# A change to a kernel

A Trainium2 kernel in Tile. Each change is traced through the code before it is run; then its result is given, and at the end why.

## The inputs

From the reference program:

~~~python
D_MODEL = 1024
BATCH = 1
SEQ = 512
DEPTH = 2
GRID_W = 64
CTX_LEN = 256
HEAD_DIM = 64
NA_HEADS = D_MODEL // 2 // HEAD_DIM
NA_WIN_ROWS = 8
NA_WIN_COLS = 16
DIFF_HEAD_DIM = 64
DIFF_V_DIM = 2 * DIFF_HEAD_DIM
DIFF_HEADS = D_MODEL // 2 // DIFF_V_DIM
NA_WIDTH = NA_HEADS * HEAD_DIM
DIFF_QK_WIDTH = DIFF_HEADS * 2 * DIFF_HEAD_DIM
DIFF_V_WIDTH = DIFF_HEADS * DIFF_V_DIM
ATTN_IN_WIDTH = 3 * NA_WIDTH + 2 * DIFF_QK_WIDTH + DIFF_V_WIDTH
ATTN_OUT_WIDTH = NA_WIDTH + DIFF_V_WIDTH
ATTN_SPLITS = [NA_WIDTH, 2 * NA_WIDTH, 3 * NA_WIDTH,
               3 * NA_WIDTH + DIFF_QK_WIDTH, 3 * NA_WIDTH + 2 * DIFF_QK_WIDTH]
CONV_WIDTH = 3
D_FF = 2816
ROPE_THETA = 10000.0
ATTN_BLOCK = 128
N_MOD = 9
N_ATTN_LAYERS = (DEPTH + 1) // 2
N_CONV_LAYERS = DEPTH // 2
EPS = 1e-6
NEG_INF = -1e30
kernel_name = "hybrid_natten_diffattn_shortconv_macaron_dit"
_drawn_inputs = setup_inputs
def setup_inputs(seed: int = 0) -> dict:
    key = jax.random.key(seed)
    ks = jax.random.split(key, 20)
    nrm = lambda k, shape, s: jax.random.normal(k, shape, jnp.float32) * s
    D = D_MODEL
    return {
        "x": nrm(ks[0], (BATCH, SEQ, D), 1.0),
        "c": nrm(ks[1], (BATCH, D), 1.0),
        "ctx": nrm(ks[2], (BATCH, CTX_LEN, D), 1.0),
        "c_ctx": nrm(ks[3], (D,), 1.0),
        "mod_w": nrm(ks[4], (DEPTH, D, N_MOD * D), D ** -0.5),
        "mod_b": nrm(ks[5], (DEPTH, N_MOD * D), 0.01),
        "norm_g": 1.0 + nrm(ks[6], (DEPTH, 3, D), 0.1),
        "ffn_w_gate": nrm(ks[7], (DEPTH, 2, D, D_FF), D ** -0.5),
        "ffn_w_up": nrm(ks[8], (DEPTH, 2, D, D_FF), D ** -0.5),
        "ffn_w_down": nrm(ks[9], (DEPTH, 2, D_FF, D), D_FF ** -0.5),
        "attn_w_in": nrm(ks[10], (N_ATTN_LAYERS, D, ATTN_IN_WIDTH), D ** -0.5),
        "attn_w_out": nrm(ks[11], (N_ATTN_LAYERS, ATTN_OUT_WIDTH, D), ATTN_OUT_WIDTH ** -0.5),
        "na_rpb": nrm(ks[12], (N_ATTN_LAYERS, NA_HEADS, 2 * NA_WIN_ROWS - 1, 2 * NA_WIN_COLS - 1), 0.2),
        "diff_lambda": nrm(ks[13], (N_ATTN_LAYERS, 4, DIFF_HEAD_DIM), 0.1),
        "diff_subln_g": 1.0 + nrm(ks[14], (N_ATTN_LAYERS, DIFF_V_DIM), 0.1),
        "conv_w_in": nrm(ks[15], (N_CONV_LAYERS, D, 3 * D), D ** -0.5),
        "conv_w_out": nrm(ks[16], (N_CONV_LAYERS, D, D), D ** -0.5),
        "conv_w": nrm(ks[17], (N_CONV_LAYERS, CONV_WIDTH, D), CONV_WIDTH ** -0.5),
        "final_g": 1.0 + nrm(ks[18], (D,), 0.1),
    }
def setup_inputs(seed=0):
    import zlib
    import numpy as np
    out = dict(_drawn_inputs(seed))
    spreads = {}
    factors = {'na_rpb': 4.622, 'diff_lambda': 8.0}
    for name, (base, spread) in spreads.items():
        noise = np.random.default_rng([zlib.crc32(name.encode()), seed]).standard_normal(out[name].shape)
        drawn = base * np.exp(spread * noise) if base else spread * noise
        out[name] = __import__('jax').numpy.asarray(drawn.astype(out[name].dtype))
    for name, factor in factors.items():
        out[name] = (out[name] * factor).astype(out[name].dtype)
    return out
~~~

## The kernel

This version passes the check below.

~~~python
import math
import numpy as np
import concourse.bass as bass
import concourse.tile as tile
from concourse import mybir
from concourse.masks import make_identity
F32 = mybir.dt.float32
F32R = mybir.dt.float32r
AF = mybir.ActivationFunctionType
ALU = mybir.AluOpType
AX = mybir.AxisListType
PSUM = bass.MemoryType.PSUM
P = 128
D = 1024
KD = D // P
N = 512
NC = 256
NT = N + NC
DFF = 2816
NF = DFF // P
ROWS = 8
GRID_W = 64
EPS = 1e-6
LAM_INIT = 0.8 - 0.6 * math.exp(-0.3 * 0)
BLOCKS = [(0, 4), (4, 4), (8, 4), (12, 6), (18, 4)]
BLOCKS0 = [(0, 6), (6, 6), (12, 6), (18, 4)]
SEG_LAT = (0, N)
SEG_CTX = (N, NT)
def build(tc, A, out):
    nc = tc.nc
    from contextlib import ExitStack
    with ExitStack() as es:
        const = es.enter_context(tc.tile_pool(name="const", bufs=1))
        sm = es.enter_context(tc.tile_pool(name="small", bufs=1))
        wp = es.enter_context(tc.tile_pool(name="w", bufs=1))
        dp = es.enter_context(tc.tile_pool(name="data", bufs=1))
        pp = es.enter_context(tc.tile_pool(name="ps", bufs=1, space=PSUM))
        dr = es.enter_context(tc.tile_pool(name="dram", bufs=1, space=bass.MemoryType.DRAM))
        cnt = [0]
        def uid(s):
            cnt[0] += 1
            return f"{s}{cnt[0]}"
        BUFS = {"xn": 16, "h": 12, "P": 4,
                "x": 12, "sc": 2, "pj": 6, "pv": 4, "P1": 4, "aux": 4}
        def dt_(tag, shape=(P, N), dtype=F32):
            return dp.tile(list(shape), dtype, tag=tag, bufs=BUFS[tag], name=uid(tag))
        def tt_(tag, shape=(P, NT), dtype=F32):
            return dp.tile(list(shape), dtype, tag=tag, bufs=BUFS[tag], name=uid(tag))
        def tmp(n):
            if n > 256:
                return dt_("pj")
            return dp.tile([P, 256], F32, tag="nh", bufs=10, name=uid("nh"))
        turn = [0]
        def acc(tag=None):
            if tag is None:
                turn[0] ^= 1
                tag = ("pj", "pv")[turn[0]]
            return pp.tile([P, N], F32, tag=tag, bufs=2, name=uid("acc"))
        def acc2(shape=(P, 2 * N)):
            return pp.tile(list(shape), F32, tag="S", bufs=2, name=uid("S"))
        def small(n, dtype=F32, bufs=1, tag=None):
            t = tag or uid("s")
            return sm.tile([P, n], dtype, tag=t, bufs=bufs, name=uid("sm"))
        wl_eng = [nc.vector]
        def load_w(src, n=1024):
            raw = wp.tile([P, 1024], F32, tag="raw", bufs=2, name=uid("raw"))
            nc.sync.dma_start(raw[:, :n], src)
            hi = wp.tile([P, 1024], F32R, tag="wh", bufs=3, name=uid("wh"))
            lo = wp.tile([P, 1024], F32R, tag="wl", bufs=3, name=uid("wl"))
            nc.scalar.activation(hi[:, :n], raw[:, :n], AF.Copy)
            wl_eng[0].tensor_tensor(lo[:, :n], raw[:, :n], hi[:, :n], op=ALU.subtract)
            return hi, lo
        def split(hi, lo, src, scale=None):
            if scale is None:
                nc.scalar.activation(hi, src, AF.Copy)
                nc.vector.tensor_tensor(lo, src, hi, op=ALU.subtract)
            else:
                nc.scalar.activation(hi, src, AF.Copy, scale=scale)
                nc.vector.scalar_tensor_tensor(lo, src, scale, hi, op0=ALU.mult, op1=ALU.subtract)
        last_mm = [None]
        def after_mm(i):
            tc.add_manual_dep(i.ins, last_mm[0].ins.name,
                              mybir.DependencyInfo(mybir.DependencyClass.NoSync, mybir.DependencyReason.DATA),
                              reason="pace")
        def mm3(outs, w, x, segs, first, last):
            (wh, wl), (xh, xl) = w, x
            for ti, (a, b) in enumerate(((wh, xh), (wh, xl), (wl, xh))):
                for o, (s0, s1) in zip(outs, segs):
                    last_mm[0] = nc.tensor.matmul(o, a, b[:, s0:s1], start=first and ti == 0, stop=last and ti == 2)
        def kslice(w, k):
            return tuple(t[:, k * P:(k + 1) * P] for t in w)
        ident = const.tile([P, P], F32, name="ident")
        make_identity(nc, ident)
        ones = const.tile([P, P], F32, name="ones")
        nc.vector.memset(ones, 1.0)
        epsb = const.tile([P, 1], F32, name="epsb")
        nc.vector.memset(epsb, EPS)
        x = [dt_("x") for _ in range(KD)]
        xc = [dt_("x") for _ in range(KD // 2)]
        XC = [xc[k // 2][:, (k % 2) * NC:(k % 2 + 1) * NC] for k in range(KD)]
        sc = {}
        def load_c(nm):
            sc[nm] = [dt_("sc" if nm == "c" else "pv") for _ in range(2)]
            for h in range(2):
                nc.sync.dma_start(sc[nm][h], A[nm][h * N:(h + 1) * N].partition_broadcast(P))
            for h in range(2):
                nc.scalar.activation(sc[nm][h], sc[nm][h], AF.Silu)
        load_c("c")
        for k in range(KD):
            nc.sync.dma_start(x[k], A["xT"][:, k, :])
        modb = const.tile([P, 144], F32, name="modb")
        nc.sync.dma_start(modb, A["modb"])
        ng = const.tile([P, 56], F32, name="ng")
        nc.sync.dma_start(ng, A["ng"])
        cw = const.tile([P, 24], F32, name="cw")
        subg = const.tile([P, 1], F32, name="subg")
        mod = {}
        def mod_col(l, m, s):
            if (l, m, s) not in mod:
                mod[l, m, s] = small(KD, tag=f"mod{l}{m}{s}")
            return mod[l, m, s]
        def mod_step(l, m, ch, dve, pool=(), paced=True, early=False):
            halves = []
            for h in range(2):
                raw = tt_("h")[:, :N] if early else dt_("aux")
                nc.sync.dma_start(raw, A["modw"][l, m, :, ch, h * N:(h + 1) * N])
                halves.append(raw)
            for s in tuple(dve) + tuple(pool):
                o = mod_col(l, m, s)
                pt = small(4, bufs=6, tag="part")
                for h, raw in enumerate(halves):
                    if s in pool:
                        pr = dt_("P1")
                        nc.gpsimd.tensor_mul(pr, raw, sc[s][h])
                    for q in range(2):
                        c = slice(q * 256, (q + 1) * 256)
                        a = pt[:, 2 * h + q:2 * h + q + 1]
                        if s in pool:
                            junk = small(256, mybir.dt.bfloat16, bufs=2, tag="junkA")
                            nc.scalar.activation(junk, pr[:, c], AF.Copy, accum_out=a)
                        else:
                            junk = small(256, mybir.dt.bfloat16, bufs=2, tag="junk")
                            i = nc.vector.scalar_tensor_tensor(junk, raw[:, c], 1.0, sc[s][h][:, c],
                                                               op0=ALU.mult, op1=ALU.mult, accum_out=a)
                            if paced:
                                after_mm(i)
                nc.vector.tensor_reduce(o[:, ch:ch + 1], pt, axis=AX.X, op=ALU.add)
                c = l * 72 + m * 8 + ch
                nc.vector.tensor_add(o[:, ch:ch + 1], o[:, ch:ch + 1], modb[:, c:c + 1])
        bg = []
        for l, m in [(0, m) for m in (2, 4, 3, 5, 7, 6, 8)] + [(1, m) for m in (1, 0, 2, 4, 3, 5, 7, 6, 8)]:
            for ch in range(KD):
                bg.append((l, m, ch, ("c",), ("c_ctx",) if l == 0 and m <= 4 else ()))
        def background(n):
            for _ in range(n):
                if bg:
                    mod_step(*bg.pop(0))
        def need(l, m):
            while any(b[0] == l and b[1] == m for b in bg):
                mod_step(*bg.pop(0))
        def mod_scale(l, m, i, s="c", out=None, ks=slice(0, KD)):
            o = small(KD, tag=uid("ms")) if out is None else out
            g = ng[:, (3 * l + i) * 8:(3 * l + i) * 8 + 8]
            nc.vector.scalar_tensor_tensor(o[:, ks], mod[l, m, s][:, ks], 1.0, g[:, ks], op0=ALU.add, op1=ALU.mult)
            return o
        def rsqrt(ps, n, width):
            y0 = tmp(n)
            nc.scalar.activation(y0[:, :n], ps, AF.Abs_reciprocal_sqrt, bias=epsb, scale=1.0 / width)
            v = tmp(n)
            nc.vector.tensor_scalar(v[:, :n], ps, -0.5 / width, -0.5 * EPS, op0=ALU.mult, op1=ALU.add)
            w = tmp(n)
            nc.scalar.activation(w[:, :n], y0[:, :n], AF.Square)
            nc.vector.tensor_mul(v[:, :n], v[:, :n], w[:, :n])
            nc.vector.scalar_tensor_tensor(y0[:, :n], v[:, :n], 1.5, y0[:, :n], op0=ALU.add, op1=ALU.mult)
            return y0[:, :n]
        class Norm:
            def __init__(self, n):
                self.n, self.ss, self.k = n, [None, None], 0
            def add(self, xk, pre=False):
                n, i = self.n, self.k // 4
                sq = tmp(n)
                nc.scalar.activation(sq[:, :n], xk, AF.Square)
                if self.ss[i] is None:
                    self.ss[i] = sq
                else:
                    (nc.gpsimd, nc.vector)[i].tensor_add(self.ss[i][:, :n], self.ss[i][:, :n], sq[:, :n])
                self.k += 1
                if pre and self.k == 5:
                    nc.scalar.activation(small(1, tag="pre"), sq[:, 0:1], AF.Abs_reciprocal_sqrt, bias=epsb, scale=0.0)
            def inv(self):
                n = self.n
                ps = acc("pv")
                for i in range(2):
                    nc.tensor.matmul(ps[:, :n], ones, self.ss[i][:, :n], start=i == 0, stop=i == 1)
                return rsqrt(ps[:, :n], n, D)
        def modulate_chunk(k, xk, y, s, b, hi, lo):
            n = xk.shape[-1]
            t = tmp(n)
            nc.vector.scalar_tensor_tensor(t[:, :n], xk, s[:, k:k + 1], y, op0=ALU.mult, op1=ALU.mult)
            if n <= 256 and k % 3 == 2:
                nc.scalar.activation(t[:, :n], t[:, :n], AF.Identity, bias=b[:, k:k + 1])
                nc.scalar.activation(hi, t[:, :n], AF.Copy)
                nc.gpsimd.tensor_tensor(lo, t[:, :n], hi, op=ALU.subtract)
                return
            nc.scalar.activation(hi, t[:, :n], AF.Identity, bias=b[:, k:k + 1])
            nc.vector.scalar_tensor_tensor(lo, t[:, :n], b[:, k:k + 1], hi, op0=ALU.add, op1=ALU.subtract)
        HALVES = [(0, 256), (256, 512)]
        def xseg(d, seg):
            return XC[d] if seg[0] >= N else x[d][:, seg[0]:seg[1]]
        class Entry:
            def __init__(self, l, i, ms, mb, segs):
                self.key, self.segs = (l, i, ms, mb), segs
                self.xn = [None] * KD
                self.norms = [Norm(s1 - s0) for s0, s1 in segs]
                self.y = [None] * len(segs)
                self.s = {}
            def stats(self, si):
                self.y[si] = self.norms[si].inv()
            def chunks(self, si, ks=range(KD)):
                l, i, ms, mb = self.key
                s0, s1 = self.segs[si]
                st = "c_ctx" if s0 >= N else "c"
                if st not in self.s:
                    need(l, ms)
                    need(l, mb)
                    self.s[st] = mod_scale(l, ms, i, st)
                for k in ks:
                    if self.xn[k] is None:
                        self.xn[k] = (tt_("xn", dtype=F32R), tt_("xn", dtype=F32R))
                    hi, lo = self.xn[k]
                    modulate_chunk(k, xseg(k, (s0, s1)), self.y[si], self.s[st], mod[l, mb, st],
                                   hi[:, s0:s1], lo[:, s0:s1])
        class Head:
            def __init__(self, units):
                self.w = [load_w(u[0]) for u in units]
                self.units = units
            def run(self, e, si, ks=range(KD)):
                seg = e.segs[si]
                for k in ks:
                    for w, (_, outs) in zip(self.w, self.units):
                        if seg in outs:
                            mm3([outs[seg]], kslice(w, k), e.xn[k], [seg], k == 0, k == KD - 1)
        def seg_outs(ps, segs):
            return {s: ps[:, s[0]:s[1]] for s in segs}
        def transition(e, down, head):
            n = len(e.segs)
            h = None
            for si in range(n):
                down(si)
                if si >= 1 and si == n - 1:
                    e.chunks(0, range(0, 4))
                e.stats(si)
            e.chunks(0, range(4, KD))
            h = head()
            h.run(e, 0)
            for si in range(1, n):
                e.chunks(si)
                h.run(e, si)
            return h
        class FFN:
            def __init__(self, fi, ctx, gates, bgn):
                self.fi, self.ctx, self.gates, self.bgn = fi, ctx, gates, bgn
                self.segs = [SEG_LAT, SEG_CTX] if ctx else [SEG_LAT]
                self.hs = {}
                self.blocks = BLOCKS if fi else BLOCKS0
            def head(self):
                fi = self.fi
                self.S = [acc2(), acc2()]
                S = self.S
                return Head([(A["wg"][fi, 0], seg_outs(S[0], HALVES)),
                             (A["wu"][fi, 0], {s: S[0][:, N + s[0]:N + s[1]] for s in HALVES}),
                             (A["wg"][fi, 1], seg_outs(S[1], HALVES))])
            def out(self, f, g, u, segs, c0, c1):
                if f not in self.hs:
                    self.hs[f] = (tt_("h", dtype=F32R), tt_("h", dtype=F32R))
                hi, lo = self.hs[f]
                sl = tt_("P")
                for gg, uu, (s0, s1) in zip(g, u, segs):
                    nc.scalar.activation(sl[:, s0:s1], gg, AF.Silu)
                    nc.vector.tensor_mul(sl[:, s0:s1], sl[:, s0:s1], uu)
                split(hi[:, c0:c1], lo[:, c0:c1], sl[:, c0:c1])
                return sl[:, c0:c1]
            def gate_up(self, e, f, segs, halves=False):
                fi = self.fi
                ws = (load_w(A["wg"][fi, f]), load_w(A["wu"][fi, f]))
                g, u = [], []
                for s in segs:
                    if s == SEG_LAT:
                        S = acc2()
                        g.append(S[:, :N])
                        u.append(S[:, N:])
                    else:
                        g.append(acc()[:, :NC])
                        u.append(acc()[:, :NC])
                for w, o in zip(ws, (g, u)):
                    for k in range(KD):
                        mm3(o, kslice(w, k), e.xn[k], segs, k == 0, k == KD - 1)
                if halves:
                    for s0, s1 in HALVES:
                        sl = self.out(f, [g[0][:, s0:s1]], [u[0][:, s0:s1]], [(s0, s1)], s0, s1)
                    if len(segs) > 1:
                        self.out(f, g[1:], u[1:], segs[1:], N, NT)
                else:
                    self.out(f, g, u, segs, segs[0][0], segs[-1][1])
                background(self.bgn)
            def after_head(self, e):
                S = self.S
                self.out(0, [S[0][:, :N]], [S[0][:, N:]], [SEG_LAT], 0, N)
                w = load_w(A["wu"][self.fi, 1])
                for k in range(KD):
                    mm3([S[1][:, N:]], kslice(w, k), e.xn[k], [SEG_LAT], k == 0, k == KD - 1)
                self.out(1, [S[1][:, :N]], [S[1][:, N:]], [SEG_LAT], 0, N)
                background(self.bgn)
            def evict(self, d, seg, ps):
                v = xseg(d, seg)
                g = self.gv[1 if seg[0] >= N else 0]
                nc.vector.scalar_tensor_tensor(v, ps, g[:, d:d + 1], v, op0=ALU.mult, op1=ALU.add)
            def down_src(self, bi, d0):
                f0, nf = self.blocks[bi]
                dpu = 8 // nf
                return A["wd"][self.fi, :, f0 * D + d0 * nf * P:f0 * D + (d0 + dpu) * nf * P], dpu * nf * P
            def down(self, bi):
                f0, nf = self.blocks[bi]
                dpu = 8 // nf
                segs = self.segs
                for d0 in range(0, KD, dpu):
                    w = load_w(*self.down_src(bi, d0))
                    for dd in range(dpu):
                        oo = [acc()[:, :s1 - s0] for s0, s1 in segs]
                        for j in range(nf):
                            mm3(oo, kslice(w, dd * nf + j), self.hs[f0 + j], segs, j == 0, j == nf - 1)
                        for o, s in zip(oo, segs):
                            self.evict(d0 + dd, s, o)
            def body(self, e, first=2):
                for bi, (f0, nf) in enumerate(self.blocks):
                    last = bi == len(self.blocks) - 1
                    for f in range(f0, f0 + nf):
                        if f >= first:
                            self.gate_up(e, f, self.segs, last and f == f0 + nf - 1)
                    if bi == 0:
                        self.gv = self.gates()
                    if not last:
                        self.down(bi)
            def tail(self, e2):
                bi = len(self.blocks) - 1
                f0, nf = self.blocks[bi]
                dpu = 8 // nf
                nu = KD // dpu
                held = {}
                def unit(u):
                    if u not in held:
                        if len(held) == 3:
                            del held[next(iter(held))]
                        held[u] = load_w(*self.down_src(bi, u * dpu))
                    return held[u]
                def down(si):
                    seg = e2.segs[si]
                    for n, u in enumerate(range(nu) if si % 2 == 0 else reversed(range(nu))):
                        w = unit(u)
                        oo = [acc()[:, :seg[1] - seg[0]] for _ in range(dpu)]
                        order = [(j, i) for i in range(dpu) for j in range(nf)]
                        if si == 0 and n == 0:
                            order = [(j, i) for j in range(nf) for i in range(dpu)]
                        for j, i in order:
                            mm3([oo[i]], kslice(w, i * nf + j), self.hs[f0 + j], [seg], j == 0, j == nf - 1)
                            if j == nf - 1:
                                d = u * dpu + i
                                self.evict(d, seg, oo[i])
                                e2.norms[si].add(xseg(d, seg), si == 0)
                return down
        def half_gate(l, m, s="c"):
            o = small(KD, tag=uid("hg"))
            nc.vector.tensor_scalar(o, mod[l, m, s], 0.5, None, op0=ALU.mult)
            return o
        def gates_fn(l, m, ctx):
            def f():
                need(l, m)
                return [half_gate(l, m)] + ([half_gate(l, m, "c_ctx")] if ctx else [])
            return f
        e = Entry(0, 0, 1, 0, [SEG_LAT, SEG_CTX])
        def stats0():
            ps = acc("pv")
            for k in range(KD):
                sq = tt_("P")[:, :N]
                nc.scalar.activation(sq, x[k], AF.Square)
                nc.tensor.matmul(ps, ones, sq, start=k == 0, stop=k == KD - 1)
            e.y[0] = rsqrt(ps, N, D)
        f0 = FFN(0, True, gates_fn(0, 2, True), 0)
        f0.S = [acc2(), acc2()]
        S = f0.S
        units = [(A["wg"][0, 0], {SEG_LAT: S[0][:, :N]}), (A["wu"][0, 0], {SEG_LAT: S[0][:, N:]}),
                 (A["wg"][0, 1], {SEG_LAT: S[1][:, :N]})]
        s0 = small(KD, tag="s0")
        e.s["c"] = s0
        h = None
        stats0()
        for ch in range(KD):
            mod_step(0, 1, ch, ("c",), paced=False, early=True)
            mod_step(0, 0, ch, (), ("c",), paced=False, early=True)
            if ch == 0:
                h = Head(units)
            mod_scale(0, 1, 0, out=s0, ks=slice(ch, ch + 1))
            e.chunks(0, [ch])
            h.run(e, 0, [ch])
        f0.after_head(e)
        load_c("c_ctx")
        for k in range(KD // 2):
            nc.sync.dma_start(xc[k], A["ctxT"][:, k, :])
        for k in range(KD):
            e.norms[1].add(XC[k])
        e.stats(1)
        nc.sync.dma_start(cw, A["convw"])
        nc.sync.dma_start(subg, A["subg"])
        for f in range(2, 6):
            f0.gate_up(e, f, [SEG_LAT])
            for ch in range((f - 2) * 2, (f - 1) * 2):
                mod_step(0, 1, ch, ("c_ctx",), paced=False)
                mod_step(0, 0, ch, (), ("c_ctx",), paced=False)
            if f >= 4:
                background(1)
        e.chunks(1)
        for f in range(6):
            f0.gate_up(e, f, [SEG_CTX])
            background(1)
        f0.bgn = 3
        f0.body(e, 6)
        e = Entry(0, 1, 4, 3, HALVES + [SEG_CTX])
        win = A["win"]
        def head0():
            f = [acc("pj"), acc("pj"), acc("pv")]
            head0.o = ([f[0]], [f[1], f[2][:, :NC]])
            return Head([(win[2, 0], seg_outs(f[0], HALVES)),
                         (win[3, 0], {**seg_outs(f[1], HALVES), SEG_CTX: f[2][:, :NC]})])
        transition(e, f0.tail(e), head0)
        xn = e.xn
        xd = [dr.tile([P, N], F32, name=uid("xd")) for _ in range(KD)]
        for k in range(KD):
            nc.sync.dma_start(xd[k], x[k])
        lamb = dt_("P1")
        nc.sync.dma_start(lamb[:, :256], A["lam"].partition_broadcast(P))
        ld = small(2)
        for i in range(2):
            junk = small(256, mybir.dt.bfloat16, bufs=2, tag="junk")
            nc.vector.scalar_tensor_tensor(junk[:, :64], lamb[:, 128 * i:128 * i + 64], 1.0,
                                           lamb[:, 128 * i + 64:128 * i + 128],
                                           op0=ALU.mult, op1=ALU.mult, accum_out=ld[:, i:i + 1])
        le = small(2)
        nc.scalar.activation(le, ld, AF.Exp)
        nlam = small(1)
        nc.vector.tensor_sub(nlam, le[:, 1:2], le[:, 0:1])
        nc.vector.tensor_scalar(nlam, nlam, -LAM_INIT, None, op0=ALU.add)
        subs = small(1)
        nc.vector.tensor_scalar(subs, subg, 1.0 - LAM_INIT, None, op0=ALU.mult)
        cosT, sinT = dt_("x"), dt_("x")
        nc.sync.dma_start(cosT, A["cos"])
        nc.sync.dma_start(sinT, A["sin"])
        TERMS = ((0, 0), (0, 1), (1, 0))
        wl_eng[0] = nc.gpsimd
        def proj_fm(src, segs, res):
            w = load_w(src)
            o = [acc("pj")[:, :s1 - s0] for s0, s1 in segs]
            for k in range(KD):
                mm3(o, kslice(w, k), xn[k], segs, k == 0, k == KD - 1)
                yield sum(s1 - s0 for s0, s1 in segs) * 3 * 0.00042
            res.extend(o)
        def proj_v(src, res):
            w = [load_w(src[:, i * 1024:(i + 1) * 1024]) for i in range(2)]
            vt = [(tt_("h", (P, 3, 256), F32R), tt_("h", (P, 3, 256), F32R)) for _ in range(2)]
            for t in range(6):
                o = acc("pj")[:, :256]
                for k in range(KD):
                    ws = [q[:, (k % 4) * 256:(k % 4 + 1) * 256] for q in w[k // 4]]
                    xs = [q[:, t * P:(t + 1) * P] for q in xn[k]]
                    for ti, (a, b) in enumerate(((xs[0], ws[0]), (xs[0], ws[1]), (xs[1], ws[0]))):
                        last_mm[0] = nc.tensor.matmul(o, a, b, start=k == 0 and ti == 0, stop=k == KD - 1 and ti == 2)
                    if k % 4 == 3:
                        yield 1.3
                hi, lo = vt[t // 3]
                split(hi[:, t % 3, :], lo[:, t % 3, :], o)
            res.extend((vt[t // 3][0][:, t % 3, :], vt[t // 3][1][:, t % 3, :]) for t in range(6))
        def rope(o, scale):
            q = dt_("pj")
            nc.scalar.activation(q, o, AF.Copy, scale=scale)
            r = dt_("pj")
            nc.vector.stream_shuffle(r, q, [i ^ 1 for i in range(32)])
            nc.vector.tensor_mul(r, r, sinT)
            nc.gpsimd.tensor_mul(q, q, cosT)
            nc.vector.tensor_add(r, r, q)
            return r
        H2 = (slice(0, 64), slice(64, P))
        Q, K, V, done = {}, {}, {}, set()
        def q_parts(q, src, dst, scale):
            qa, ql = q
            for m in range(2):
                for r in (H2[m], H2[1 - m]):
                    if scale is None:
                        nc.scalar.activation(dst(qa[m])[r], src[H2[m]], AF.Copy)
                    else:
                        nc.scalar.activation(dst(qa[m])[r], src[H2[m]], AF.Copy, scale=scale)
                if scale is None:
                    nc.vector.tensor_tensor(dst(ql)[H2[m]], src[H2[m]], dst(qa[m])[H2[m]], op=ALU.subtract)
                else:
                    nc.vector.scalar_tensor_tensor(dst(ql)[H2[m]], src[H2[m]], scale, dst(qa[m])[H2[m]],
                                                   op0=ALU.mult, op1=ALU.subtract)
        def q_out(key, o):
            q = ((dt_("pj", dtype=F32R), dt_("pj", dtype=F32R)), dt_("pj", dtype=F32R))
            if key[0] == "d":
                q_parts(q, rope(o[0], 0.125), lambda z: z, None)
            else:
                ends = lambda z: z.rearrange("p (a b) -> p a b", b=64)
                q_parts(q, ends(o[0])[:, 0:8:7, :], lambda z: ends(z[:, 0:P]), 0.125)
                q_parts(q, o[0][:, 64:448], lambda z: z[:, P:N], 0.125)
            Q[key] = q
        def k_out(key, o):
            k = (tt_("h", dtype=F32R), tt_("h", dtype=F32R))
            src = rope(o[0], 1.0) if key[0] == "d" else o[0]
            for s, (c0, c1) in ((src, SEG_LAT), (o[1], SEG_CTX)):
                for m in range(2):
                    nc.scalar.activation(k[m][H2[m], c0:c1], s[H2[m]], AF.Copy)
                    nc.vector.tensor_tensor(k[m][H2[1 - m], c0:c1], s[H2[m]], k[m][H2[m], c0:c1], op=ALU.subtract)
            K[key] = k
            done.add(key)
        def score(out, key, m, qs, ks):
            (qa, ql), k = Q[key], K[key]
            nc.tensor.matmul(out, qa[m][:, qs], ks(k[m]), start=True, stop=False)
            nc.tensor.matmul(out, ql[H2[m], qs], ks(k[m][H2[m]]), start=False, stop=True)
        def proj_qk(key):
            g = 2 if key[0] == "d" else 0
            o = []
            yield from proj_fm(win[g, key[1]], [SEG_LAT], o)
            q_out(key, o)
            o = []
            yield from proj_fm(win[g + 1, key[1]], [SEG_LAT, SEG_CTX], o)
            k_out(key, o)
        def proj_vh(kind, half):
            o = []
            yield from proj_v(A["wv"][1 if kind == "d" else 0, half], o)
            V[kind, half] = o
            done.add(("v", kind, half))
        outs = {}
        def out_proj(half):
            hl = []
            for j in range(4):
                hi, lo = tt_("xn", dtype=F32R), tt_("xn", dtype=F32R)
                split(hi[:, :N], lo[:, :N], outs[4 * half + j])
                hl.append((hi, lo))
            return hl
        need(0, 5)
        g5 = mod[0, 5, "c"]
        def out_proj_d():
            hl = out_proj(1)
            for d0 in range(0, KD, 2):
                w = load_w(A["wout"][1, d0 // 2])
                for dd in range(2):
                    d = d0 + dd
                    o = acc()
                    for j in range(4):
                        mm3([o], kslice(w, dd * 4 + j), hl[j], [SEG_LAT], j == 0, j == 3)
                        yield 0.65
                    nc.vector.scalar_tensor_tensor(x[d], o, g5[:, d:d + 1], x[d], op0=ALU.mult, op1=ALU.add)
        def reload_x():
            for k in range(KD):
                x[k] = tt_("xn")[:, :N]
                after_mm(nc.sync.dma_start(x[k], xd[k]))
            yield 0.0
        def projections():
            for half in range(2):
                if half:
                    yield from proj_qk(("d", 2))
                yield from proj_vh("d", half)
                yield from proj_qk(("d", 2 * half + 1))
            for half in range(2):
                yield from proj_qk(("n", 2 * half))
                yield from proj_vh("n", half)
                yield from proj_qk(("n", 2 * half + 1))
            yield from reload_x()
        class Diff:
            def __init__(self, h, tp):
                self.h, self.tp = h, tp
                self.needs = [("d", h)]
                self.vneeds = [("v", "d", h // 2)]
            def scores(self):
                h = self.h
                self.pd = []
                for t in (2 * self.tp, 2 * self.tp + 1):
                    st = small(10, bufs=4, tag="dst")
                    p0 = tt_("P")
                    p1 = (dt_("P1"), dt_("P1"))
                    for m in range(2):
                        S = acc2()
                        for s0, s1 in (SEG_LAT, SEG_CTX):
                            score(S[:, s0:s1], ("d", h), m, slice(t * P, (t + 1) * P), lambda z: z[:, s0:s1])
                        nc.vector.tensor_reduce(st[:, m:m + 1], S[:, :NT], axis=AX.X, op=ALU.max, negate=True)
                        if m == 0:
                            nc.scalar.activation(p0, S[:, :NT], AF.Exp, bias=st[:, 0:1], accum_out=st[:, 2:3])
                        else:
                            nc.scalar.activation(p1[0], S[:, :N], AF.Exp, bias=st[:, 1:2], accum_out=st[:, 3:4])
                            nc.scalar.activation(p1[1][:, :NC], S[:, N:NT], AF.Exp, bias=st[:, 1:2], accum_out=st[:, 4:5])
                        yield 0.98
                    nc.vector.tensor_add(st[:, 3:4], st[:, 3:4], st[:, 4:5])
                    nc.vector.reciprocal(st[:, 5:7], st[:, 2:4])
                    nc.vector.tensor_mul(st[:, 7:8], st[:, 6:7], nlam)
                    nc.vector.tensor_scalar(p0, p0, st[:, 5:6], None, op0=ALU.mult)
                    nc.vector.scalar_tensor_tensor(p0[:, :N], p1[0], st[:, 7:8], p0[:, :N], op0=ALU.mult, op1=ALU.add)
                    nc.vector.scalar_tensor_tensor(p0[:, N:], p1[1][:, :NC], st[:, 7:8], p0[:, N:],
                                                   op0=ALU.mult, op1=ALU.add)
                    self.pd.append(p0)
            def values(self):
                h, tp = self.h, self.tp
                v = V["d", h // 2]
                vs = slice((h % 2) * P, (h % 2 + 1) * P)
                o = None
                ps = []
                for c2 in range(4):
                    if c2 < 3:
                        pt = acc("pv")
                        for c in range(2):
                            for t in range(2):
                                nc.tensor.transpose(pt[:, c * 256 + t * P:c * 256 + (t + 1) * P],
                                                    self.pd[t][:, (2 * c2 + c) * P:(2 * c2 + c + 1) * P], ident)
                        p = (dt_("pv", dtype=F32R), dt_("pv", dtype=F32R))
                        split(p[0], p[1], pt)
                        ps.append(p)
                        yield 0.54
                    if c2 == 0:
                        continue
                    if o is None:
                        o = acc("pv")[:, :256]
                    c2 -= 1
                    p = ps[c2]
                    for c in range(2):
                        for ti, (a, b) in enumerate(TERMS):
                            cc = 2 * c2 + c
                            nc.tensor.matmul(o, v[cc][a][:, vs], p[b][:, c * 256:(c + 1) * 256],
                                             start=cc == 0 and ti == 0, stop=cc == 5 and ti == 2)
                    yield 0.66
                if tp == 0:
                    outs[4 + h] = dt_("x")
                r = outs[4 + h][:, tp * 256:(tp + 1) * 256]
                sq = tmp(256)
                nc.scalar.activation(sq[:, :256], o, AF.Square)
                ps = acc("pv")[:, :256]
                nc.tensor.matmul(ps, ones, sq[:, :256], start=True, stop=True)
                y = rsqrt(ps, 256, P)
                nc.vector.scalar_tensor_tensor(r, o, subs, y, op0=ALU.mult, op1=ALU.mult)
                yield 0.43
        def na_bias(h):
            b = dt_("aux")
            nc.gpsimd.memset(b, -1e30)
            wn = A["rpb"][h]
            for a in range(16):
                nc.sync.dma_start(b[a * 8:a * 8 + 8, a * 8:a * 8 + 128], wn[:, 7 * 8:23 * 8])
            for a in range(8):
                nc.sync.dma_start(b[a * 8:a * 8 + 8, 256:384], wn[:, (15 - a) * 8:(31 - a) * 8])
                nc.sync.dma_start(b[64 + a * 8:72 + a * 8, 384:512], wn[:, (7 - a) * 8:(23 - a) * 8])
            return b
        class Na:
            def __init__(self, pr, i):
                self.pr, self.i = pr, i
                self.needs = [("n", pr)]
                self.vneeds = [("v", "n", pr // 2)]
            def scores(self):
                bias = na_bias(2 * self.pr + self.i)
                self.Ps = []
                for tp in range(2):
                    S = acc2((P, 2, N))
                    st = small(8, bufs=4, tag="nst")
                    for j in range(2):
                        t = 2 * tp + j
                        if t == 0:
                            ks = lambda z: z[:, 0:N].rearrange("p (a b) -> p a b", b=P)[:, 0:4:3, :]
                        else:
                            ks = lambda z: z[:, (t - 1) * P:(t + 1) * P]
                        score(S[:, j, 0:256], ("n", self.pr), self.i, slice(t * P, (t + 1) * P), ks)
                        score(S[:, j, 256:512], ("n", self.pr), self.i, slice(t * P, (t + 1) * P), lambda z: z[:, N:NT])
                        bt = bias[:, 256:512] if t == 0 else bias[:, 0:256]
                        nc.vector.tensor_add(S[:, j, 0:256], S[:, j, 0:256], bt)
                        yield 0.65
                    nc.vector.tensor_reduce(st[:, 0:2], S, axis=AX.X, op=ALU.max, negate=True)
                    for j in range(2):
                        pm = dt_("P1") if tp == 0 else tt_("P")[:, :N]
                        nc.scalar.activation(pm, S[:, j, :], AF.Exp, bias=st[:, j:j + 1], accum_out=st[:, 2 + j:3 + j])
                        self.Ps.append(pm)
                    nc.vector.reciprocal(st[:, 4:6], st[:, 2:4])
                    for j in range(2):
                        pm = self.Ps[2 * tp + j]
                        nc.vector.tensor_scalar(pm, pm, st[:, 4 + j:5 + j], None, op0=ALU.mult)
                    yield 0.0
            def values(self):
                Ps, pr = self.Ps, self.pr
                v = V["n", pr // 2]
                vs = slice((pr % 2) * P, (pr % 2 + 1) * P)
                R = slice(self.i * 64, self.i * 64 + 64)
                o = acc("pv")
                def pv(p, c0, n, chunk, dst, first, last):
                    for ti, (a, b) in enumerate(TERMS):
                        rhs = p[b][:, c0:c0 + n]
                        if len(dst.shape) == 3:
                            rhs = rhs.rearrange("p (a b) -> p a b", b=P)
                        nc.tensor.matmul(dst, v[chunk][a][:, vs], rhs, start=first and ti == 0,
                                         stop=last and ti == 2, skip_group_check=True)
                def transposes(step):
                    pt = acc("pv")
                    dsts = []
                    if step < 2:
                        src = [Ps[t][:, 256 + step * P:256 + (step + 1) * P] for t in range(4)]
                        dsts = [(4 + step, 0, N, o)]
                    else:
                        src = []
                        for ci in range(2):
                            c = 2 * (step - 2) + ci
                            if c == 3:
                                src += [Ps[0][:, P:2 * P], Ps[3][:, P:2 * P]]
                                dst = o.rearrange("p (a b) -> p a b", b=P)[:, 0:4:3, :]
                            elif c == 0:
                                src += [Ps[0][:, 0:P], Ps[1][:, 0:P]]
                                dst = o[:, 0:256]
                            else:
                                src += [Ps[c][:, P:2 * P], Ps[c + 1][:, 0:P]]
                                dst = o[:, c * P:(c + 2) * P]
                            dsts.append((c, ci * 256, 256, dst))
                    for i, z in enumerate(src):
                        nc.tensor.transpose(pt[:, i * P:(i + 1) * P], z, ident)
                    p = (dt_("pv", dtype=F32R), dt_("pv", dtype=F32R))
                    split(p[0], p[1], pt)
                    return p, dsts
                prev = None
                for step in range(5):
                    cur = transposes(step) if step < 4 else None
                    if cur:
                        yield 0.54
                    if prev:
                        for i, (c, c0, n, dst) in enumerate(prev[1]):
                            pv(prev[0], c0, n, c, dst, c == 4, c == 3)
                        yield 0.66
                    prev = cur
                if self.i == 0:
                    outs[pr] = dt_("x")
                r = outs[pr]
                nc.scalar.activation(r[R, 64:448], o[R, P:N], AF.Copy)
                nc.scalar.activation(r[R, :].rearrange("p (a b) -> p a b", b=64)[:, 0:8:7, :],
                                     o[R, 0:P].rearrange("p (a b) -> p a b", b=64), AF.Copy)
                if pr == 3 and self.i == 0:
                    done.add("na_late")
        q_out(("d", 0), head0.o[0])
        k_out(("d", 0), head0.o[1])
        units = [Diff(h, tp) for h in range(4) for tp in range(2)] + [Na(pr, i) for pr in range(4) for i in range(2)]
        def alternate(a, b):
            gens = [g for g in (a, b) if g is not None]
            while gens:
                for g in list(gens):
                    try:
                        yield next(g)
                    except StopIteration:
                        gens.remove(g)
        def attention():
            for key in units[0].needs:
                yield key
            yield from units[0].scores()
            for i, u in enumerate(units):
                nxt = units[i + 1] if i + 1 < len(units) else None
                for key in u.vneeds + (nxt.needs if nxt else []):
                    yield key
                yield from alternate(nxt.scores() if nxt else None, u.values())
        stream = projections()
        state = {"left": 120.0, "att": 119.0}
        def advance():
            try:
                c = next(stream)
            except StopIteration:
                return False
            state["left"] -= c
            return True
        debt = 0.0
        for step in attention():
            if isinstance(step, tuple):
                while step not in done:
                    assert advance()
                continue
            ratio = max(state["left"], 0.0) / max(state["att"], 1.0)
            debt += step * ratio
            state["att"] -= step
            before = state["left"]
            while debt > 0:
                if not advance():
                    break
                debt -= before - state["left"]
                before = state["left"]
        while advance():
            pass
        wl_eng[0] = nc.vector
        for _ in out_proj_d():
            pass
        e = Entry(0, 2, 7, 6, HALVES)
        hl = out_proj(0)
        nat = lambda z, s: z.rearrange("p (c r) -> p r c", r=ROWS)[:, s[0] // 64:s[1] // 64, :]
        xold = list(x)
        for d in range(KD):
            x[d] = dt_("x")
        for d0 in range(0, KD, 2):
            w = load_w(A["wout"][0, d0 // 2])
            for dd in range(2):
                d = d0 + dd
                o = acc()
                for j in range(4):
                    mm3([o], kslice(w, dd * 4 + j), hl[j], [SEG_LAT], j == 0, j == 3)
                for si, s in enumerate(HALVES):
                    nc.vector.scalar_tensor_tensor(x[d][:, s[0]:s[1]].rearrange("p (r c) -> p r c", c=GRID_W), nat(o, s),
                                                   g5[:, d:d + 1], nat(xold[d], s), op0=ALU.mult, op1=ALU.add)
                    e.norms[si].add(x[d][:, s[0]:s[1]], si == 0)
        f1 = FFN(1, False, gates_fn(0, 8, False), 2)
        transition(e, lambda si: None, f1.head)
        f1.after_head(e)
        f1.body(e)
        e2 = Entry(1, 0, 1, 0, HALVES)
        f2 = FFN(2, False, gates_fn(1, 2, False), 2)
        transition(e2, f1.tail(e2), f2.head)
        e = e2
        f2.after_head(e)
        f2.body(e)
        e2 = Entry(1, 1, 4, 3, HALVES)
        cin = A["cin"]
        def head1():
            head1.o = [acc() for _ in range(3)]
            return Head([(cin[i, 0], seg_outs(o, HALVES)) for i, o in zip((1, 2, 0), head1.o)])
        transition(e2, f2.tail(e2), head1)
        e = e2
        zs = []
        for d in range(KD):
            o = head1.o
            if d:
                o = []
                for i in (1, 2, 0):
                    ps = acc()
                    w = load_w(cin[i, d])
                    for k in range(KD):
                        mm3([ps], kslice(w, k), e.xn[k], [SEG_LAT], k == 0, k == KD - 1)
                    o.append(ps)
            cs = dt_("pj")
            nc.scalar.activation(cs, o[0], AF.Copy)
            nc.vector.tensor_mul(cs, cs, o[1])
            v = dt_("pj")
            nc.vector.tensor_scalar(v, cs, cw[:, 8 + d:9 + d], None, op0=ALU.mult)
            nc.vector.scalar_tensor_tensor(v[:, 1:], cs[:, :N - 1], cw[:, d:d + 1], v[:, 1:], op0=ALU.mult, op1=ALU.add)
            nc.vector.scalar_tensor_tensor(v[:, :N - 1], cs[:, 1:], cw[:, 16 + d:17 + d], v[:, :N - 1],
                                           op0=ALU.mult, op1=ALU.add)
            nc.vector.tensor_mul(v, v, o[2])
            z = tuple(tt_("h", dtype=F32R)[:, :N] if d < 6 else dt_("x", dtype=F32R) for _ in range(2))
            split(z[0], z[1], v)
            zs.append(z)
            background(1)
        need(1, 5)
        g5 = mod[1, 5, "c"]
        e2 = Entry(1, 2, 7, 6, HALVES)
        for d in range(KD):
            w = load_w(A["cout"][d])
            o = acc()
            for k in range(KD):
                mm3([o], kslice(w, k), zs[k], [SEG_LAT], k == 0, k == KD - 1)
            for si, s in enumerate(HALVES):
                v = xseg(d, s)
                nc.vector.scalar_tensor_tensor(v, o[:, s[0]:s[1]], g5[:, d:d + 1], v, op0=ALU.mult, op1=ALU.add)
                e2.norms[si].add(v, si == 0)
        f3 = FFN(3, False, gates_fn(1, 8, False), 0)
        transition(e2, lambda si: None, f3.head)
        e = e2
        f3.after_head(e)
        f3.body(e)
        e2 = Entry(1, 2, 7, 6, HALVES)
        down = f3.tail(e2)
        for si, (s0, s1) in enumerate(HALVES):
            down(si)
            e2.stats(si)
            for k in range(KD):
                o = tmp(256)
                nc.vector.scalar_tensor_tensor(o, x[k][:, s0:s1], ng[:, 48 + k:49 + k], e2.y[si], op0=ALU.mult, op1=ALU.mult)
                nc.sync.dma_start(out[:, k, s0:s1], o)
def _layout(inputs):
    f = {k: np.asarray(v) for k, v in inputs.items()}
    c_ = np.ascontiguousarray
    A = {}
    tok = np.arange(N).reshape(ROWS, GRID_W).T.reshape(-1)
    fm = lambda z: z.T.reshape(KD, P, -1).transpose(1, 0, 2)
    A["xT"] = c_(fm(f["x"][0][tok]))
    A["ctxT"] = c_(fm(f["ctx"][0]).reshape(P, KD // 2, 2 * NC))
    A["c"] = c_(f["c"].reshape(D))
    A["c_ctx"] = c_(f["c_ctx"].reshape(D))
    A["modw"] = c_(f["mod_w"].reshape(2, D, 9, KD, P).transpose(0, 2, 4, 3, 1))
    A["modb"] = c_(f["mod_b"].reshape(2 * 9 * KD, P).T)
    A["ng"] = c_(np.concatenate([f["norm_g"].reshape(6 * KD, P), f["final_g"].reshape(KD, P)]).T)
    A["convw"] = c_(f["conv_w"].reshape(3 * KD, P).T)
    A["subg"] = c_(f["diff_subln_g"].reshape(P, 1))
    A["lam"] = c_(f["diff_lambda"].reshape(256))
    def up(w):
        s = w.shape
        z = w.reshape(*s[:-2], KD, P, s[-1] // P, P)
        z = np.moveaxis(z, -2, -4)
        z = np.swapaxes(z, -3, -2)
        return z.reshape(*s[:-2], s[-1] // P, P, D)
    A["wg"] = c_(up(f["ffn_w_gate"].reshape(4, D, DFF)))
    A["wu"] = c_(up(f["ffn_w_up"].reshape(4, D, DFF)))
    wd = f["ffn_w_down"].reshape(4, NF, P, KD, P)
    A["wd"] = c_(np.stack([np.concatenate([wd[i, f0:f0 + nf].transpose(1, 2, 0, 3).reshape(P, -1) for f0, nf in bl], axis=-1)
                           for i, bl in enumerate([BLOCKS0, BLOCKS, BLOCKS, BLOCKS])]))
    wi = f["attn_w_in"][0]
    cols = [wi[:, i * 512:(i + 1) * 512] for i in range(6)]
    A["win"] = c_(np.stack([up(cols[i]) for i in (0, 1, 3, 4)]))
    v = np.stack([cols[2], cols[5]]).reshape(2, KD, P, 2, 256)
    A["wv"] = c_(v.transpose(0, 3, 2, 1, 4).reshape(2, 2, P, 2048))
    wo = f["attn_w_out"][0].reshape(2, 4, P, 4, 2, P)
    A["wout"] = c_(wo.transpose(0, 3, 2, 4, 1, 5).reshape(2, 4, P, D))
    A["cin"] = c_(up(f["conv_w_in"][0]).reshape(3, KD, P, D))
    A["cout"] = c_(up(f["conv_w_out"][0]))
    rpb = f["na_rpb"][0]
    rows = np.arange(8)[None, :] - np.arange(8)[:, None] + 7
    A["rpb"] = c_(rpb[:, rows, :].transpose(0, 1, 3, 2).reshape(8, 8, 248))
    inv = np.float32(10000.0) ** (-np.arange(16, dtype=np.float32) / np.float32(16))
    row = (tok // GRID_W).astype(np.float32)
    col = (tok % GRID_W).astype(np.float32)
    ang = np.concatenate([row[:, None] * inv, col[:, None] * inv], axis=-1)
    pi = (np.arange(P) % 64) // 2
    sgn = np.where(np.arange(P) % 2 == 0, -1.0, 1.0).astype(np.float32)
    A["cos"] = c_(np.cos(ang).astype(np.float32).T[pi])
    A["sin"] = c_(np.sin(ang).astype(np.float32).T[pi] * sgn[:, None])
    return A
def kernel(**inputs):
    import concourse.bacc as bacc
    from concourse.bass_utils import run_bass_kernel_spmd
    arrays = _layout(inputs)
    nc = bacc.Bacc("TRN2", target_bir_lowering=False, num_devices=1)
    A = {n: nc.dram_tensor(n, a.shape, mybir.dt.from_np(a.dtype), kind="ExternalInput").ap() for n, a in arrays.items()}
    out = nc.dram_tensor("out", (P, KD, N), F32, kind="ExternalOutput").ap()
    with tile.TileContext(nc) as tc:
        build(tc, A, out)
    r = run_bass_kernel_spmd(nc, [arrays], core_ids=[0])
    o = r.results[0]["out"]
    return np.ascontiguousarray(np.asarray(o).transpose(2, 1, 0).reshape(1, N, D))
~~~

## The check

Each version is built for the chip and then run in the instruction-level simulator with its race detector on. The run must end, and the outputs must be finite and agree with the reference within bounds. A version can fail by a data race, a semaphore race, a deadlock, NaN or inf, wrong values, a read of memory that it has not written, or a refusal by the build. The simulator fills memory that was never written with NaN and refuses most reads of bytes that still belong to an earlier tile. Tile gives a tile its slot at its first write; tiles of one tag take their slots in the order in which the code first writes them, while other ready work may be reordered; a deadlock over slots is found when the kernel is built.

## Change 1, to the kernel above

~~~diff
--- before.py
+++ after.py
@@ -24,6 +24,7 @@
 LAM_INIT = 0.8 - 0.6 * math.exp(-0.3 * 0)
 BLOCKS = [(0, 4), (4, 4), (8, 4), (12, 6), (18, 4)]
 BLOCKS0 = [(0, 6), (6, 6), (12, 6), (18, 4)]
+CH, RK = 2, 4
 SEG_LAT = (0, N)
 SEG_CTX = (N, NT)
 def build(tc, A, out):
@@ -244,15 +245,23 @@
             return {s: ps[:, s[0]:s[1]] for s in segs}
         def transition(e, down, head):
             n = len(e.segs)
-            h = None
+            ready = [(0, k) for k in range(KD)]
+            def chunks(m):
+                for _ in range(m):
+                    if ready:
+                        si, k = ready.pop(0)
+                        e.chunks(si, [k])
             for si in range(n):
-                down(si)
-                if si >= 1 and si == n - 1:
-                    e.chunks(0, range(0, 4))
-                e.stats(si)
-            e.chunks(0, range(4, KD))
+                for i, _ in enumerate(down(si)):
+                    if si == n - 1 and n > 1:
+                        chunks(CH)
+                if si < n - 1:
+                    e.stats(si)
+            chunks(KD)
             h = head()
-            h.run(e, 0)
+            h.run(e, 0, range(0, RK))
+            e.stats(n - 1)
+            h.run(e, 0, range(RK, KD))
             for si in range(1, n):
                 e.chunks(si)
                 h.run(e, si)
@@ -367,6 +376,7 @@
                                 d = u * dpu + i
                                 self.evict(d, seg, oo[i])
                                 e2.norms[si].add(xseg(d, seg), si == 0)
+                        yield
                 return down
         def half_gate(l, m, s="c"):
             o = small(KD, tag=uid("hg"))
@@ -809,7 +819,7 @@
                                                    g5[:, d:d + 1], nat(xold[d], s), op0=ALU.mult, op1=ALU.add)
                     e.norms[si].add(x[d][:, s[0]:s[1]], si == 0)
         f1 = FFN(1, False, gates_fn(0, 8, False), 2)
-        transition(e, lambda si: None, f1.head)
+        transition(e, lambda si: (), f1.head)
         f1.after_head(e)
         f1.body(e)
         e2 = Entry(1, 0, 1, 0, HALVES)
@@ -862,14 +872,15 @@
                 nc.vector.scalar_tensor_tensor(v, o[:, s[0]:s[1]], g5[:, d:d + 1], v, op0=ALU.mult, op1=ALU.add)
                 e2.norms[si].add(v, si == 0)
         f3 = FFN(3, False, gates_fn(1, 8, False), 0)
-        transition(e2, lambda si: None, f3.head)
+        transition(e2, lambda si: (), f3.head)
         e = e2
         f3.after_head(e)
         f3.body(e)
         e2 = Entry(1, 2, 7, 6, HALVES)
         down = f3.tail(e2)
         for si, (s0, s1) in enumerate(HALVES):
-            down(si)
+            for _ in down(si):
+                pass
             e2.stats(si)
             for k in range(KD):
                 o = tmp(256)
~~~

### Trace

1. The diff, hunk by hunk.
   - Constants: adds `CH, RK = 2, 4`.
   - `transition`: chunks of segment 0 are issued through a `ready` list between units of the last `down`. `e.stats(n - 1)` moves behind `head()` and the first `RK` slices of `h.run(e, 0)`. It touches data tags `xn`, `nh` and `pj`, PSUM tags `pj`, `pv` and `S`, and weight tags `wh`/`wl`.
   - `tail`: `down` gains a `yield` after each unit and becomes a generator.
   - The f1 and f3 transitions pass `lambda si: ()`.
   - Final loop: iterates `down(si)` with `pass`.

2. Generator plumbing. Is any `down` called without being consumed? `transition` uses `enumerate(down(si))`, and the last section uses `for _ in down(si): pass`. Both exhaust it. The `yield` sits in the `for n, u` body, so there are nu yields: nf = 4, dpu = 2, nu = 4. `enumerate(())` is legal and yields nothing. All tail work is still emitted.

3. Chunk counts. With n = 2 and a real tail, si = 1 gives 4 yields of `chunks(2)`, so k = 0,1, then 2,3, 4,5 and 6,7. The list is then empty and `chunks(KD)` does nothing. With n = 3 the same happens at si = 2. With the empty lambda, `chunks(KD)` issues all eight. No chunk is lost or doubled, and `y[0]` is set by `e.stats(0)` after the first `down`, before any chunk reads it. For n = 3, `y[1]` is set after si = 1, and `e.stats(2)` comes before `e.chunks(2)`. For n = 2, `e.stats(1)` comes before `e.chunks(1)`. Every `y[si]` is written before it is read.

4. Do early chunks read x too soon, or overwrite live xn? A chunk of segment 0 reads `x[k][:, 0:256]`, which `down(0)` evicted for all eight d; the last `down` writes other columns or XC. The sixteen `xn` tiles of the previous entry are last read by `gate_up`, before the tail. Tag `xn` has 16 slots and the new entry needs 8 × 2. This closes.

5. SBUF tag `nh`, bufs 10. While chunks run, the held tiles are `y[0]`, for n = 3 also `y[1]`, and the two `ss` tiles of the last norm. One `sq` or one `t` adds to that, and later the three temporaries of `rsqrt`. That gives at most 2 + 2 + 3 = 7, with a further transient one at a time, so the tag has room. The moved `need(l, ms)` inside `e.chunks` issues `mod_step` between units. Its `after_mm` points to a matmul already emitted, so it cannot point forward.

6. Accumulation groups. Does the split of `h.run(e, 0)` into k 0–3 and 4–7 disturb a group? The flags are `k == 0` and `k == KD - 1`, so start and stop land on k = 0 and k = 7. In between, `inv` issues its two `ones` matmuls into its own `pv` tile, which is another bank. The Trainium skill's PSUM page says a first matmul clears has_written bits of its own 2 KiB bank only, so the partial sums are kept. Segment 1 starts in the same bank only after segment 0 has finished.

7. PSUM slots are next, since `inv` takes `ps = acc("pv")` while the head's outputs are open. Tag `pv` has `bufs=2`. How many `pv` slots do the heads hold at that point?
   - `head0`: `f = [acc("pj"), acc("pj"), acc("pv")]`. `f[2]` serves only SEG_CTX and is first written at si = 2, after the statistics. No `pv` slot is held by the head, so this one is clear.
   - `FFN.head` (f1, f2, f3): outputs are two `acc2()` tiles of tag `S`, two slots, with no `pv`. Clear.
   - `head1`: `head1.o = [acc() for _ in range(3)]`, with tags alternating by `turn`. Either pj, pv, pj or pv, pj, pv results. The parity decides.

8. Parity of untagged `acc()` calls. `turn` starts at 0 and `turn[0] ^= 1` precedes the pick, so call 1 gives `pv`, call 2 gives `pj`. Calls before `head1`:
   - `stats0`, `inv`, `head0`, `proj_fm`, `proj_v`, `Diff` and `Na` pass tags: 0 calls.
   - `gate_up` with SEG_CTX: 2 per f, over six f and then f 6–21, so 12 + 32. SEG_LAT uses `acc2`.
   - `f0.down`: 2 segments × 8 d = 16 per block.
   - `f1.down` and `f2.down`: 8 per block.
   - Each tail `down(si)`: 4 units × 2 = 8.
   - `out_proj_d`: 8. The projection loop on `A["wout"][0, ...]`: 8.
   
   Every term is even. So at `head1` `turn[0]` is 0 and the three calls give `pv`, `pj`, `pv`. The tail of f2 is complete by then, with 16 calls, also even.

9. Following that transition, `transition(e2, f2.tail(e2), head1)`, n = 2. `h.run(e, 0, range(0, RK))` at k = 0 goes through the units: `mm3` to `o[0]` (pv), to `o[1]` (pj), to `o[2]` (pv). Both `pv` slots now belong to `o[0]` and `o[2]`. After k = 3, `e.stats(1)` asks for a third `pv` tile: `ps = acc("pv")`, first written by `nc.tensor.matmul(ps[:, :n], ones, ...)`.

10. Who frees a `pv` slot? `o[0]` is last read by `nc.scalar.activation(cs, o[0], AF.Copy)`, and `o[2]` by `nc.vector.tensor_mul(v, v, o[2])`, both in the conv loop at d = 0. They come after `h.run(e, 1)`, which writes columns 256:512 of both tiles and reads `e.xn[k][:, 256:512]`. Those columns are written by `e.chunks(1)`, which multiplies by `self.y[1]`. `y[1]` is `rsqrt` of `ps`. So `ps` needs a slot that is freed only after instructions that need `ps`.

11. Could reordering rescue it by placing the `ps` matmul ahead of `o[0]` or `o[2]`? Tiles of one tag are first written in code order, so `o[0]` and `o[2]` at k = 0 come before `ps`. The earlier form called `e.stats(si)` for every segment before `head()`, so `ps` had come and gone before the `pv` outputs were opened. The cycle depends on no timing.

12. Other places. Weight tags `wh`/`wl` have 3 slots; a head takes at most 3 weights after the tail's last use, and nothing loads between its runs. The f3 transition uses `S` tiles, so its `pv` demand is one.

13. Weighing. No race, value or operand fault appeared. The certain fault is the cycle over tag `pv` in the `head1` transition: two slots held by open outputs, and a third tile needed to complete those outputs. It exists on every schedule, so the forecast is a slot deadlock found while the kernel is built.

Verdict before the run: it deadlocks (chance of passing: 3 in 100).

### Result

The version deadlocked.

~~~text
DeadlockException: Deadlock detected!
Tile acc3534_16934 (needed by I-16935, InstMatmult from kernel.py::195) is waiting for a slot of tag 'pv' of pool 'ps' (bufs=2); all of that tag's slots are held by acc3522_16877, acc3524_16879.
Tile wh3552_17102 (needed by I-17104, InstActivation from kernel.py::71) is waiting for a slot of tag 'wh' of pool 'w' (bufs=3); all of that tag's slots are held by wh3526_16882, wh3529_16888, wh3532_16894.
Tile raw3559_17162 (needed by I-17163, InstDMACopy from kernel.py::68) is waiting for a slot of tag 'raw' of pool 'w' (bufs=2); all of that tag's slots are held by raw3551_17100, raw3555_17131.
If the tiles on a line above must be live at the same time, raise bufs= for their tag or give some of them another tag.
  line 944, in kernel: with tile.TileContext(nc) as tc:
~~~

## Trying a fix

Steps 9 and 10 found it. The needed acc3534 is `ps` in `inv`. The holders of both `pv` slots (bufs=2), acc3522 and acc3524, are `o[0]` and `o[2]` of `head1`. The `wh` and `raw` lines are later conv-loop loads, stuck behind the same cycle.

~~~diff
--- before.py
+++ after.py
@@ -832,5 +832,5 @@
         cin = A["cin"]
         def head1():
-            head1.o = [acc() for _ in range(3)]
+            head1.o = [acc("pj"), acc("pv"), acc("pj")]
             return Head([(cin[i, 0], seg_outs(o, HALVES)) for i, o in zip((1, 2, 0), head1.o)])
         transition(e2, f2.tail(e2), head1)
~~~

The head now holds two `pj` slots and one `pv` slot, so `ps` gets the other `pv` slot and `y[1]` can be finished. PSUM space is unchanged. The parity of later `acc()` calls shifts, but the conv loop and the f3 tail free their tiles in code order. The head's three weights still fit `wh`. What remains is a race or a slot fault that the build never reached; that seems unlikely. Chance of passing: 92 in 100.

The patched version passed the check.

The run confirms that the slot cycle is gone and that the build, the race detector and the values hold; the patched version was not run on a chip. The patch cures the fault for the check. It adds no explicit dependency and keeps the whole change: the three outputs, which the parity gave the tags `pv`, `pj`, `pv`, now have the fixed tags `pj`, `pv`, `pj`. No other head needs mending: `head0` first writes its one `pv` tile after the statistics, and `FFN.head` uses `S`.

## Why change 1 failed

The deciding rule is in the check's text: a tile takes its slot at its first write, and tiles of one tag are first written in code order. The statistics' tile therefore cannot overtake head outputs whose completion needs its result. Before the change, `transition` called `e.stats(si)` for every segment ahead of `h = head()`, so no head output held a `pv` slot at that point.

On a chip. The build stops while the instructions are being ordered, so no program exists and nothing reaches a chip.

The trace in hindsight. The forecast was right. Step 8 decided it with the parity count, which holds when recounted, and steps 9 to 11 close the cycle. Two side remarks are wrong and change nothing. Step 1 lists data tag `pj`, but every segment in a `transition` is 256 wide, so `tmp` uses `nh`. Step 5 says that `need` issues `mod_step` between units, but `background` has already popped those columns before each tail: 56 entries by the end of `f0.body`, 42 more in f1, the rest in f2. The failing run bears out the parity and the claim that code order within a tag prevents a rescue. The patched version passed, so the check found no second fault behind the first.

To carry over. When a change moves a PSUM-using step behind accumulations that are already open, count the slots those accumulations hold in its tag, resolving any alternating tag by its call parity, and, where they leave no slot for the step, check whether freeing one needs that step's result.
